# A change to a kernel

A Trainium2 kernel in Tile for eight cores. Each change is traced through the code before it is run; then its result is given, and at the end why.

## The inputs

From the reference program:

~~~python
D_MODEL = 1024
BATCH = 1
SEQ = 512
DEPTH = 2
D_FF = 2816
LRU_WIDTH = 1024
LRU_HEADS = 4
LRU_HEAD_DIM = LRU_WIDTH // LRU_HEADS
LRU_CONV = 4
LRU_PAD = (2, 1)
LRU_C = 8.0
SC_WIDTH = 512
SC_CONV = 3
SC_PAD = (1, 1)
SGU_WIDTH = 512
SGU_HEADS = 4
SGU_HEAD_DIM = SGU_WIDTH // SGU_HEADS
CHUNK = 128
N_BRANCH = 3
EPS = 1e-6
_PART = (LRU_WIDTH, LRU_WIDTH, SC_WIDTH, SC_WIDTH, SC_WIDTH,
         SGU_WIDTH, SGU_WIDTH, N_BRANCH * D_MODEL)
D_IN = sum(_PART)
SPLIT_POINTS = tuple(int(p) for p in np.cumsum(_PART)[:-1])
kernel_name = "hybrid_rglru_shortconv_sgu_encoder"
_first_inputs = setup_float32
_narrow_inputs = setup_float32
~~~

The reference program's inputs, by name, type and shape, before any split over the cores:

~~~text
x: bfloat16 [1, 512, 1024]
ffn1_pre_g: bfloat16 [2, 1024]
ffn1_w_gate: bfloat16 [2, 1024, 2816]
ffn1_w_up: bfloat16 [2, 1024, 2816]
ffn1_w_down: bfloat16 [2, 2816, 1024]
ffn1_post_g: bfloat16 [2, 1024]
mix_pre_g: bfloat16 [2, 1024]
w_in: bfloat16 [2, 1024, 7680]
lru_conv_w: bfloat16 [2, 4, 1024]
lru_conv_b: bfloat16 [2, 1024]
lru_wa: bfloat16 [2, 2, 4, 256, 256]
lru_ba: bfloat16 [2, 2, 1024]
lru_wx: bfloat16 [2, 2, 4, 256, 256]
lru_bx: bfloat16 [2, 2, 1024]
lru_lambda: bfloat16 [2, 2, 1024]
lru_w_out: bfloat16 [2, 1024, 1024]
sc_conv_w: bfloat16 [2, 3, 512]
sc_w_out: bfloat16 [2, 512, 1024]
sgu_ln_g: bfloat16 [2, 512]
sgu_ln_b: bfloat16 [2, 512]
sgu_w_s: bfloat16 [2, 4, 128, 128]
sgu_b: bfloat16 [2, 4, 128]
sgu_w_out: bfloat16 [2, 512, 1024]
w_o: bfloat16 [2, 1024, 1024]
mix_post_g: bfloat16 [2, 1024]
ffn2_pre_g: bfloat16 [2, 1024]
ffn2_w_gate: bfloat16 [2, 1024, 2816]
ffn2_w_up: bfloat16 [2, 1024, 2816]
ffn2_w_down: bfloat16 [2, 2816, 1024]
ffn2_post_g: bfloat16 [2, 1024]
~~~

## The kernel

This version passes the check below.

~~~python
from concourse import mybir
import concourse.bass as bass
from concourse.masks import make_identity
FP = mybir.dt.float32
BF = mybir.dt.bfloat16
I32 = mybir.dt.int32
A = mybir.AluOpType
AF = mybir.ActivationFunctionType
AX = mybir.AxisListType.X
CORES = ("core_a", "core_b", "hbm")
GROUPS = [list(range(8))]
L, D, F, S = 2, 1024, 2816, 512
FS = F // 8
NCH, CH = 4, 128
T = CH // 8
EPS = 1e-6
def input_shard_spec():
    return {
        "ffn1_w_gate": (None, None, CORES),
        "ffn1_w_up": (None, None, CORES),
        "ffn1_w_down": (None, CORES, None),
        "ffn2_w_gate": (None, None, CORES),
        "ffn2_w_up": (None, None, CORES),
        "ffn2_w_down": (None, CORES, None),
        "lru_wa": (None, None, ("core_a", "core_b"), None, "hbm"),
        "lru_wx": (None, None, ("core_a", "core_b"), None, "hbm"),
        "lru_ba": (None, None, CORES),
        "lru_bx": (None, None, CORES),
        "lru_lambda": (None, None, CORES),
        "lru_w_out": (None, None, CORES),
        "sc_conv_w": (None, None, CORES),
        "sc_w_out": (None, None, CORES),
        "sgu_ln_g": (None, CORES),
        "sgu_ln_b": (None, CORES),
        "sgu_w_s": (None, ("core_a", "core_b"), None, None),
        "sgu_b": (None, ("core_a", "core_b"), None),
        "sgu_w_out": (None, None, CORES),
        "w_o": (None, CORES, None),
    }
def kernel(tc, ins, outs):
    nc = tc.nc
    V, SC, PE, GP, SY = nc.vector, nc.scalar, nc.tensor, nc.gpsimd, nc.sync
    pid = SY.partition_id()
    out = outs[0]
    with (
        tc.sbuf_pool(name="const", bufs=1) as cst,
        tc.sbuf_pool(name="wts", bufs=2) as wp,
        tc.sbuf_pool(name="act", bufs=1) as ap,
        tc.sbuf_pool(name="tmp", bufs=2) as tp,
        tc.psum_pool(name="ps", bufs=7) as ps,
        tc.psum_pool(name="pss", bufs=1) as pss,
    ):
        def bank(dt=FP, n=512):
            return ps.tile([128, n], dt, name="bank", tag="bank")
        x_in = []
        for c in range(NCH):
            t = ap.tile([128, D], BF, name=f"xin{c}", tag=f"recv{c}")
            SY.dma_start(out=t[:], in_=ins["x"][0, c * CH:(c + 1) * CH, :])
            x_in.append(t)
        xown = ap.tile([NCH * T, D], BF, name="xown", tag="xc")
        for c in range(NCH):
            SY.dma_start(out=xown[c * T:(c + 1) * T, :], in_=ins["x"][0, bass.ds(pid * T + c * CH, T), :])
        ident = cst.tile([128, 128], BF, name="ident")
        make_identity(nc, ident[:])
        ones = cst.tile([128, 128], BF, name="ones")
        V.memset(ones[:], 1.0 / D)
        one_row = cst.tile([1, 128], BF, name="one_row")
        V.memset(one_row[:], 1.0)
        gains = {}
        for n, mul in (("ffn1_pre_g", 1.0), ("ffn1_post_g", 0.5), ("mix_pre_g", 1.0), ("mix_post_g", 1.0),
                       ("ffn2_pre_g", 1.0), ("ffn2_post_g", 0.5)):
            raw = cst.tile([128, L, 8], BF, name=n + "_b")
            SC.dma_start(out=raw[:], in_=ins[n][:, :].rearrange("l (p k) -> p l k", p=128))
            if mul != 1.0:
                g = cst.tile([128, L, 8], FP, name=n)
                V.tensor_scalar(out=g[:], in0=raw[:], scalar1=mul, scalar2=None, op0=A.mult)
                raw = g
            gains[n] = raw
        def ffn_weights(l, which):
            wg = wp.tile([128, 8, 384], BF, name="wg", tag="wg")
            wu = wp.tile([128, 8, 384], BF, name="wu", tag="wu")
            wd = wp.tile([128, 3, D], BF, name="wd", tag="wd")
            for w, n in ((wg, "gate"), (wu, "up")):
                GP.memset(w[:, :, FS:384], 0.0)
                src = ins[f"{which}_w_{n}"][l].rearrange("(p k) f -> p k f", p=128)
                for h in range(2):
                    SY.dma_start(out=w[:, 4 * h:4 * h + 4, 0:FS], in_=src[:, 4 * h:4 * h + 4, :])
            GP.memset(wd[96:128, 2, :], 0.0)
            src = ins[f"{which}_w_down"][l]
            SY.dma_start(out=wd[:, 0:2, :], in_=src[0:256, :].rearrange("(j p) d -> p j d", p=128))
            SY.dma_start(out=wd[0:96, 2, :], in_=src[256:352, :])
            return wg, wu, wd
        OWN, OTH = pid * 128, (pid // 2) * 256 + (1 - pid % 2) * 128
        small = {}
        def load_small():
            with nc.allow_non_contiguous_dma(reason="small per-channel parameters"):
                t = cst.tile([128, L, 4, 2], BF, name="convw")
                for l in range(L):
                    for j, off in ((0, OWN), (1, OTH)):
                        SY.dma_start(out=t[:, l, :, j], in_=ins["lru_conv_w"][l][:, bass.ds(off, 128)].rearrange("k c -> c k"))
                small["convw"] = t
                t = cst.tile([128, L, 2], BF, name="convb")
                for j, off in ((0, OWN), (1, OTH)):
                    SY.dma_start(out=t[:, :, j], in_=ins["lru_conv_b"][:, bass.ds(off, 128)].rearrange("l c -> c l"))
                small["convb"] = t
                for n in ("lru_ba", "lru_bx", "lru_lambda"):
                    t = cst.tile([128, L, 2], BF, name=n)
                    SC.dma_start(out=t[:], in_=ins[n][:, :, :].rearrange("l r c -> c l r"))
                    small[n] = t
                t = cst.tile([128, L, 3], BF, name="scw")
                V.memset(t[:], 0.0)
                SC.dma_start(out=t[0:64], in_=ins["sc_conv_w"][:, :, :].rearrange("l k c -> c l k"))
                small["scw"] = t
            for n in ("sgu_ln_g", "sgu_ln_b"):
                t = cst.tile([128, L, 64], BF, name=n)
                SC.dma_start(out=t[:], in_=ins[n][:, :].partition_broadcast(128))
                small[n] = t
            t = cst.tile([128, L, 128], BF, name="wsr")
            SC.dma_start(out=t[:], in_=ins["sgu_w_s"][:, 0].rearrange("l p q -> p l q"))
            wst = cst.tile([128, L, 128], BF, name="wst")
            for l in range(L):
                pt = bank(BF, 128)
                PE.transpose(pt[:], t[:, l, :], ident[:])
                V.tensor_copy(out=wst[:, l, :], in_=pt[:])
            small["wst"] = wst
            t = cst.tile([1, L, 128], BF, name="sgub")
            SC.dma_start(out=t[:], in_=ins["sgu_b"][:, :, :].rearrange("l o p -> o l p"))
            small["sgub"] = t
            hb = cst.tile([128, 2, L, 2], FP, name="hb")
            V.tensor_scalar(out=hb[:, 0], in0=small["lru_ba"][:], scalar1=0.5, scalar2=None, op0=A.mult)
            V.tensor_scalar(out=hb[:, 1], in0=small["lru_bx"][:], scalar1=0.5, scalar2=None, op0=A.mult)
            small["hb"] = hb
            hc = cst.tile([128, 2, L, 2], FP, name="hc")
            sp = cst.tile([128, L, 2], FP, name="sp")
            SC.activation(sp[:], small["lru_lambda"][:], AF.Softplus, scale=-1.0)
            V.tensor_scalar(out=hc[:, 0], in0=sp[:], scalar1=4.0, scalar2=None, op0=A.mult)
            V.tensor_scalar(out=hc[:, 1], in0=sp[:], scalar1=-4.0, scalar2=None, op0=A.mult)
            small["hc"] = hc
            cb = cst.tile([128, L, 2], FP, name="cb")
            V.tensor_copy(out=cb[:], in_=small["convb"][:])
            small["cb"] = cb
            for l in range(L):
                dg = cst.tile([128, 2, 4, 128], BF, name=f"diag{l}")
                for j in range(2):
                    for k in range(4):
                        V.tensor_scalar(out=dg[:, j, k, :], in0=ident[:], scalar1=small["convw"][:, l, k, j:j + 1],
                                        scalar2=None, op0=A.mult)
                small[f"diag{l}"] = dg
                ds = cst.tile([128, 3, 128], BF, name=f"sdiag{l}")
                for k in range(3):
                    V.tensor_scalar(out=ds[:, k, :], in0=ident[:], scalar1=small["scw"][:, l, k:k + 1],
                                    scalar2=None, op0=A.mult)
                small[f"sdiag{l}"] = ds
        def mix_weights(l):
            src = ins["w_in"][l].rearrange("(p k) c -> p k c", p=128)
            w = {}
            def cols(name, parts):
                t = wp.tile([128, 8, 128], BF, name=name, tag=name)
                o = 0
                for off, n in parts:
                    SY.dma_start(out=t[:, :, o:o + n], in_=src[:, :, bass.ds(off, n)])
                    o += n
                w[name] = t
            cols("wx0", [(OWN + 1024, 128)])
            cols("wx1", [(OTH + 1024, 128)])
            cols("wP", [(pid * 64 + 2048, 64), (pid * 64 + 3584, 64)])
            cols("wQ", [(pid * 64 + 2560, 64), (pid * 64 + 4096, 64)])
            cols("wR", [(pid * 64 + 3072, 128)])
            cols("wG", [(OWN, 128)])
            t = wp.tile([128, 2, 2, 2, 128], BF, name="wrx", tag="wrx")
            for i, n in enumerate(("lru_wa", "lru_wx")):
                for r in range(2):
                    for kk, off in ((0, (pid % 2) * 128), (1, (1 - pid % 2) * 128)):
                        SY.dma_start(out=t[:, i, r, kk, :], in_=ins[n][l, r, 0][bass.ds(off, 128), :])
            w["wrx"] = t
            for b in range(3):
                cols(f"wm{b}", [(OWN + 4608 + b * 1024, 128)])
            t = wp.tile([128, 8, 128], BF, name="wla", tag="wla")
            SY.dma_start(out=t[:], in_=ins["lru_w_out"][l].rearrange("(r p) d -> p r d", p=128))
            w["wla"] = t
            t = wp.tile([128, 8, 128], BF, name="wbc", tag="wbc")
            SY.dma_start(out=t[0:64], in_=ins["sc_w_out"][l].rearrange("(r p) d -> p r d", p=64))
            SY.dma_start(out=t[64:128], in_=ins["sgu_w_out"][l].rearrange("(r p) d -> p r d", p=64))
            w["wbc"] = t
            t = wp.tile([128, D], BF, name="wo", tag="wo")
            SY.dma_start(out=t[:], in_=ins["w_o"][l])
            w["wo"] = t
            return w
        def rsqrt(x, n, tag):
            y = tp.tile([128, n], FP, name="rs_y", tag=f"rs_y{tag}")
            t = tp.tile([128, n], FP, name="rs_t", tag=f"rs_t{tag}")
            V.tensor_scalar(out=y[:].bitcast(I32), in0=x.bitcast(I32), scalar1=-0.5, scalar2=1597463007.0,
                            op0=A.mult, op1=A.add)
            for _ in range(2):
                V.scalar_tensor_tensor(out=t[:], in0=y[:], scalar=-0.5, in1=y[:], op0=A.mult, op1=A.mult)
                V.tensor_tensor(out=t[:], in0=t[:], in1=x, op=A.mult)
                V.scalar_tensor_tensor(out=y[:], in0=t[:], scalar=1.5, in1=y[:], op0=A.add, op1=A.mult)
            return y
        def bcast_tok(g):
            return g.unsqueeze(2).to_broadcast([128, 8, T])
        def exchange(kind, dst, src, stream, **kw):
            with tc.collective(replica_groups=GROUPS, shared_outs=[dst], sems=1, stream=stream) as cc:
                (recv,) = cc.sems
                n = cc.remote_dma_broadcast_einops(dst, src, remote_sem=recv, **kw)
                cc.wait_inc(recv, n, acquire=[dst])
        def mean_sq(v, tag):
            sq = tp.tile([128, 8, T], BF, name="sq", tag="sq" + tag)
            SC.activation(sq[:], v, AF.Square)
            ms = pss.tile([128, T], FP, name="ms", tag="ms")
            for k in range(8):
                PE.matmul(ms[:], lhsT=ones[:], rhs=sq[:, k, :], start=k == 0, stop=k == 7)
            xs = tp.tile([128, T], FP, name="msx", tag="msx" + tag)
            V.tensor_scalar(out=xs[:], in0=ms[:], scalar1=EPS, scalar2=None, op0=A.add)
            return rsqrt(xs[:], T, tag)
        xT = [None] * NCH
        def spread(c, acc, scale):
            send = ap.tile([128, 8, 8, T], BF, name=f"send{c}", tag=f"send{c}")
            recv = ap.tile([128, 8, 8 * T], BF, name=f"recv{c}", tag=f"recv{c}")
            for h in range(2):
                dst = send[:, :, 4 * h:4 * h + 4, :].rearrange("p s k t -> p k s t")
                srcp = acc[h][:].rearrange("p (k s t) -> p k s t", k=4, s=8)
                if h == 0:
                    SC.activation(dst, srcp, AF.Identity, scale=scale)
                else:
                    V.tensor_scalar(out=dst, in0=srcp, scalar1=scale, scalar2=None, op0=A.mult)
            exchange("a2a", recv[:], send[:].rearrange("p s k t -> p s (k t)"), f"c{c}", rearrange="R p S f -> S p R f")
            f = tp.tile([128, 8, T], FP, name="fsum", tag="fsum")
            V.tensor_reduce(out=f[:].rearrange("p k t -> p (k t)"), in_=recv[:].rearrange("p r f -> p f r"), op=A.add, axis=AX)
            return f
        def residual(c, f, gpost, gnext):
            rs = mean_sq(f[:], "a")
            sg = tp.tile([128, 8, T], FP, name="sg", tag="sg")
            V.tensor_tensor(out=sg[:], in0=f[:], in1=bcast_tok(gpost), op=A.mult)
            V.tensor_tensor(out=sg[:], in0=sg[:], in1=rs[:].unsqueeze(1).to_broadcast([128, 8, T]), op=A.mult)
            xn = ap.tile([128, 8, T], FP, name=f"xT{c}", tag=f"xT{c}", bufs=2)
            V.tensor_tensor(out=xn[:], in0=sg[:], in1=xT[c], op=A.add)
            xT[c] = xn[:]
            mine = ap.tile([128, 8, T], BF, name=f"mine{c}", tag=f"mine{c}")
            if gnext is None:
                V.tensor_copy(out=mine[:], in_=xn[:])
                pt = bank(BF, 1024)
                for k in range(8):
                    PE.transpose(pt[0:T, k * 128:(k + 1) * 128], mine[:, k, :], ident[:])
                row = ap.tile([T, D], BF, name=f"row{c}", tag=f"send{c}")
                SC.copy(row[:].rearrange("t (m k) -> t k m", k=8), pt[0:T, :].rearrange("t (k m) -> t k m", k=8))
                fin = ap.tile([T, 8, D], BF, name=f"fin{c}", tag="big", bufs=2)
                exchange("ag", fin[:], row[:], f"c{c}", repeat="R p f -> S p R f")
                SY.dma_start(out=out[0, c * CH:(c + 1) * CH, :].rearrange("(r t) d -> t r d", r=8), in_=fin[:])
                return None
            rs = mean_sq(xn[:], "b")
            xg = tp.tile([128, 8, T], FP, name="xg", tag="xg")
            V.tensor_tensor(out=xg[:], in0=xn[:], in1=bcast_tok(gnext), op=A.mult)
            V.tensor_tensor(out=mine[:], in0=xg[:], in1=rs[:].unsqueeze(1).to_broadcast([128, 8, T]), op=A.mult)
            every = ap.tile([128, 8, 8, T], BF, name=f"every{c}", tag=f"every{c}")
            exchange("ag", every[:].rearrange("p r k t -> p r (k t)"), mine[:].rearrange("p k t -> p (k t)"), f"c{c}",
                     repeat="R p f -> S p R f")
            return every
        def ffn(xn, w):
            wg, wu, wd = w
            pg, pu = bank(), bank()
            for p, wt in ((pg, wg), (pu, wu)):
                for j in range(3):
                    for k in range(8):
                        PE.matmul(p[:, j * CH:(j + 1) * CH], lhsT=wt[:, k, j * 128:(j + 1) * 128], rhs=xn[:, :, k, :],
                                  start=k == 0, stop=k == 7)
            sg = tp.tile([128, 3 * CH], BF, name="silu", tag="silu")
            SC.activation(sg[:], pg[:, 0:3 * CH], AF.Silu)
            h = tp.tile([128, 3, CH], BF, name="hT", tag="hT")
            V.tensor_tensor(out=h[:].rearrange("p j t -> p (j t)"), in0=pu[:, 0:3 * CH], in1=sg[:], op=A.mult)
            acc = (bank(), bank())
            for dt in range(8):
                for j in range(3):
                    PE.matmul(acc[dt // 4][:, (dt % 4) * CH:(dt % 4 + 1) * CH],
                              lhsT=wd[:, j, :].rearrange("p (m k) -> p k m", k=8)[:, dt, :], rhs=h[:, j, :],
                              start=j == 0, stop=j == 2)
            return acc
        def mixer(l, xn, w):
            xl = ap.tile([128, 2, S + 3], BF, name="xl", tag="xl")
            GP.memset(xl[:, :, 0:2], 0.0)
            GP.memset(xl[:, :, S + 2:S + 3], 0.0)
            gg = ap.tile([128, S], BF, name="gg", tag="gg")
            Pt = ap.tile([128, S], BF, name="Pt", tag="Pt")
            Qt = ap.tile([128, S], BF, name="Qt", tag="Qt")
            cx = ap.tile([128, S + 2], BF, name="cx", tag="cx")
            GP.memset(cx[:], 0.0)
            th = ap.tile([128, 3, S], BF, name="th", tag="th")
            vt = ap.tile([128, NCH, 64], FP, name="vt", tag="vt")
            st = ap.tile([128, NCH, 2], FP, name="st", tag="st")
            for c in range(NCH):
                s0, s1 = c * CH, (c + 1) * CH
                def proj(p, j, wn):
                    for k in range(8):
                        PE.matmul(p[:, j * CH:(j + 1) * CH], lhsT=w[wn][:, k, :], rhs=xn[c][:, :, k, :],
                                  start=k == 0, stop=k == 7)
                px = bank()
                proj(px, 0, "wx0")
                proj(px, 1, "wx1")
                V.tensor_copy(out=xl[:, :, 2 + s0:2 + s1], in_=px[:, 0:2 * CH].rearrange("p (j t) -> p j t", j=2))
                pg = bank()
                for j, n in enumerate(("wQ", "wP", "wR", "wG")):
                    proj(pg, j, n)
                SC.activation(Qt[64:128, s0:s1], pg[64:128, 0:CH], AF.Gelu_apprx_tanh)
                SC.activation(Pt[64:128, s0:s1], pg[64:128, CH:2 * CH], AF.Gelu_apprx_tanh)
                SC.activation(gg[:, s0:s1], pg[:, 3 * CH:4 * CH], AF.Gelu_apprx_tanh)
                V.tensor_copy(out=Qt[0:64, s0:s1], in_=pg[0:64, 0:CH])
                V.tensor_copy(out=Pt[0:64, s0:s1], in_=pg[0:64, CH:2 * CH])
                V.tensor_tensor(out=cx[0:64, 1 + s0:1 + s1], in0=pg[0:64, 2 * CH:3 * CH], in1=Qt[0:64, s0:s1], op=A.mult)
                pv = bank(BF, 128)
                PE.transpose(pv[:], Qt[:, s0:s1], ident[:])
                SC.activation(vt[:, c, :], pv[:, 64:128], AF.Identity, accum_out=st[:, c, 0:1])
                junk = tp.tile([128, 64], FP, name="junk", tag="junk")
                SC.activation(junk[:], vt[:, c, :], AF.Square, accum_out=st[:, c, 1:2])
                pm = bank()
                for b in range(3):
                    proj(pm, b, f"wm{b}")
                SC.activation(th[:, :, s0:s1], pm[:, 0:3 * CH].rearrange("p (b t) -> p b t", b=3), AF.Tanh, scale=0.5)
            stg = ap.tile([128, 8, NCH * 2], FP, name="stg", tag="stg")
            exchange("ag", stg[:], st[:].rearrange("p c s -> p (c s)"), "st", repeat="R p f -> S p R f")
            sm = tp.tile([128, NCH, 2], FP, name="sm", tag="sm")
            V.tensor_reduce(out=sm[:].rearrange("p c s -> p (c s)"), in_=stg[:].rearrange("p r f -> p f r"), op=A.add, axis=AX)
            V.tensor_scalar(out=sm[:], in0=sm[:], scalar1=1.0 / 512, scalar2=None, op0=A.mult)
            var = tp.tile([128, NCH], FP, name="var", tag="var")
            V.scalar_tensor_tensor(out=var[:], in0=sm[:, :, 0], scalar=-1.0, in1=sm[:, :, 0], op0=A.mult, op1=A.mult)
            V.tensor_tensor(out=var[:], in0=var[:], in1=sm[:, :, 1], op=A.add)
            V.tensor_scalar(out=var[:], in0=var[:], scalar1=0.0, scalar2=EPS, op0=A.max, op1=A.add)
            rs = rsqrt(var[:], NCH, "v")
            for c in range(NCH):
                V.tensor_scalar(out=vt[:, c, :], in0=vt[:, c, :], scalar1=sm[:, c, 0:1], scalar2=rs[:, c:c + 1],
                                op0=A.subtract, op1=A.mult)
            V.tensor_tensor(out=vt[:], in0=vt[:], in1=small["sgu_ln_g"][:, l].unsqueeze(1).to_broadcast([128, NCH, 64]), op=A.mult)
            vn = ap.tile([128, NCH, 128], BF, name="vn", tag="vn")
            GP.memset(vn[:, :, 0:64], 0.0)
            V.tensor_tensor(out=vn[:, :, 64:128], in0=vt[:], in1=small["sgu_ln_b"][:, l].unsqueeze(1).to_broadcast([128, NCH, 64]), op=A.add)
            pbc = ap.tile([128, S], BF, name="pbc", tag="pbc")
            pmx = bank()
            for c in range(NCH):
                PE.matmul(pmx[:, c * CH:(c + 1) * CH], lhsT=vn[:, c, :], rhs=small["wst"][:, l, :], start=True, stop=False)
                PE.matmul(pmx[:, c * CH:(c + 1) * CH], lhsT=one_row[:], rhs=small["sgub"][:, l, :], start=False, stop=True)
            V.tensor_tensor(out=pbc[64:128, :], in0=pmx[64:128, :], in1=Pt[64:128, :], op=A.mult)
            psc = bank()
            for k in range(3):
                PE.matmul(psc[:], lhsT=small[f"sdiag{l}"][:, k, :], rhs=cx[:, k:k + S], start=k == 0, stop=k == 2)
            V.tensor_tensor(out=pbc[0:64, :], in0=psc[0:64, :], in1=Pt[0:64, :], op=A.mult)
            pbcg = ap.tile([128, 8, S], BF, name="pbcg", tag="big", bufs=2)
            exchange("ag", pbcg[:], pbc[:], "bc", repeat="R p f -> S p R f")
            xc = ap.tile([128, 2, S], BF, name="xc", tag="xc")
            for j in range(2):
                pc = bank()
                for k in range(4):
                    PE.matmul(pc[:], lhsT=small[f"diag{l}"][:, j, k, :], rhs=xl[:, j, k:k + S], start=k == 0, stop=k == 3)
                SC.activation(xc[:, j, :], pc[:], AF.Identity, bias=small["cb"][:, l, j:j + 1])
            hs = []
            for r in range(2):
                zs = []
                for i in range(2):
                    pz = bank()
                    for kk in range(2):
                        PE.matmul(pz[:], lhsT=w["wrx"][:, i, r, kk, :], rhs=xc[:, kk, :], start=kk == 0, stop=kk == 1)
                    zt = tp.tile([128, S], FP, name="zt", tag=f"zt{i}")
                    SC.activation(zt[:], pz[:], AF.Tanh, scale=0.5, bias=small["hb"][:, i, l, r:r + 1])
                    zs.append(zt)
                ta, ti = zs
                at = tp.tile([128, S], FP, name="at", tag="at")
                SC.activation(at[:], ta[:], AF.Exp, scale=small["hc"][:, 1, l, r:r + 1], bias=small["hc"][:, 1, l, r:r + 1])
                tt = tp.tile([128, S], FP, name="tt", tag="tt")
                SC.activation(tt[:], ta[:], AF.Tanh, scale=small["hc"][:, 0, l, r:r + 1], bias=small["hc"][:, 0, l, r:r + 1])
                a2 = tp.tile([128, S], FP, name="a2", tag="a2")
                V.tensor_tensor(out=a2[:], in0=at[:], in1=at[:], op=A.mult)
                V.scalar_tensor_tensor(out=a2[:], in0=a2[:], scalar=1.0, in1=tt[:], op0=A.add, op1=A.mult)
                SC.activation(tt[:], a2[:], AF.Sqrt, scale=0.25)
                V.scalar_tensor_tensor(out=ti[:], in0=ti[:], scalar=1.0, in1=xc[:, 0, :], op0=A.add, op1=A.mult)
                V.tensor_tensor(out=ti[:], in0=ti[:], in1=tt[:], op=A.mult)
                h = tp.tile([128, S], FP, name="h", tag="h")
                o = slice(None) if r == 0 else slice(None, None, -1)
                V.tensor_tensor_scan(h[:, o], at[:, o], ti[:, o], 0.0, A.mult, A.add)
                hs.append(h)
            V.tensor_tensor(out=hs[0][:], in0=hs[0][:], in1=hs[1][:], op=A.add)
            pa = ap.tile([128, S], BF, name="pa", tag="pa")
            V.tensor_tensor(out=pa[:], in0=hs[0][:], in1=gg[:], op=A.mult)
            pag = ap.tile([128, 8, S], BF, name="pag", tag="big", bufs=2)
            exchange("ag", pag[:], pa[:], "a", repeat="R p f -> S p R f")
            yb, yc, ya = bank(), bank(), bank()
            for k in range(8):
                PE.matmul(yb[:], lhsT=w["wbc"][0:64, k, :], rhs=pbcg[0:64, k, :], start=k == 0, stop=k == 7)
            for k in range(8):
                PE.matmul(yc[:], lhsT=w["wbc"][64:128, k, :], rhs=pbcg[64:128, k, :], start=k == 0, stop=k == 7)
            for k in range(8):
                PE.matmul(ya[:], lhsT=w["wla"][:, k, :], rhs=pag[:, k, :], start=k == 0, stop=k == 7)
            mb = tp.tile([128, S], FP, name="mb", tag="zt0")
            mc = tp.tile([128, S], FP, name="mc", tag="zt1")
            V.scalar_tensor_tensor(out=mb[:], in0=th[:, 1, :], scalar=1.0, in1=yb[:], op0=A.add, op1=A.mult)
            V.scalar_tensor_tensor(out=mc[:], in0=th[:, 2, :], scalar=1.0, in1=yc[:], op0=A.add, op1=A.mult)
            V.tensor_tensor(out=mb[:], in0=mb[:], in1=mc[:], op=A.add)
            mm = ap.tile([128, S], BF, name="mm", tag="mm")
            ma = tp.tile([128, S], FP, name="ma", tag="a2")
            V.scalar_tensor_tensor(out=ma[:], in0=th[:, 0, :], scalar=1.0, in1=ya[:], op0=A.add, op1=A.mult)
            V.tensor_tensor(out=mm[:], in0=ma[:], in1=mb[:], op=A.add)
            res = []
            for c in range(NCH):
                acc = (bank(), bank())
                for dt in range(8):
                    PE.matmul(acc[dt // 4][:, (dt % 4) * CH:(dt % 4 + 1) * CH],
                              lhsT=w["wo"][:].rearrange("p (m k) -> p k m", k=8)[:, dt, :],
                              rhs=mm[:, c * CH:(c + 1) * CH], start=True, stop=True)
                res.append(spread(c, acc, 0.5))
            return res
        wf = ffn_weights(0, "ffn1")
        xn = []
        pT = bank(BF, 1024)
        for k in range(8):
            PE.transpose(pT[:, k * 64:(k + 1) * 64], xown[:].rearrange("t (m k) -> t k m", k=8)[:, k, :], ident[0:64, 0:64])
        for c in range(NCH):
            t = ap.tile([128, 8, T], FP, name=f"xT{c}", tag=f"xT{c}", bufs=2)
            V.tensor_copy(out=t[:], in_=pT[:, 0:512].rearrange("p (k c t) -> p k c t", k=8, c=NCH)[:, :, c, :])
            xT[c] = t[:]
        ss = cst.tile([128, NCH], FP, name="ss")
        for c in range(NCH):
            junk = tp.tile([128, D], BF, name="junkx", tag="at")
            SC.activation(junk[:], x_in[c][:], AF.Square, accum_out=ss[:, c:c + 1])
            V.tensor_scalar(out=ss[:, c:c + 1], in0=ss[:, c:c + 1], scalar1=1.0 / D, scalar2=EPS, op0=A.mult, op1=A.add)
            rs = rsqrt(ss[:, c:c + 1], 1, "x")
            xs = tp.tile([128, D], BF, name="xs", tag="tt")
            V.tensor_scalar(out=xs[:], in0=x_in[c][:], scalar1=rs[:], scalar2=None, op0=A.mult)
            pt = bank(BF, 1024)
            for k in range(8):
                PE.transpose(pt[:, k * 128:(k + 1) * 128], xs[:].rearrange("t (m k) -> t k m", k=8)[:, k, :], ident[:])
            every = ap.tile([128, 8, 8, T], BF, name=f"every{c}", tag=f"every{c}")
            for k in range(8):
                V.tensor_scalar(out=every[:, :, k, :], in0=pt[:, k * 128:(k + 1) * 128].rearrange("p (r t) -> p r t", r=8),
                                scalar1=gains["ffn1_pre_g"][:, 0, k:k + 1], scalar2=None, op0=A.mult)
            xn.append(every)
        for l in range(L):
            if l == 0:
                wm = mix_weights(0)
                load_small()
            nxt = []
            for c in range(NCH):
                f = spread(c, ffn(xn[c], wf), 1.0)
                nxt.append(residual(c, f, gains["ffn1_post_g"][:, l, :], gains["mix_pre_g"][:, l, :]))
            xn = nxt
            wf = ffn_weights(l, "ffn2")
            fs = mixer(l, xn, wm)
            xn = [residual(c, fs[c], gains["mix_post_g"][:, l, :], gains["ffn2_pre_g"][:, l, :]) for c in range(NCH)]
            if l + 1 < L:
                wm = mix_weights(l + 1)
                wf2 = ffn_weights(l + 1, "ffn1")
            nxt = []
            for c in range(NCH):
                f = spread(c, ffn(xn[c], wf), 1.0)
                nxt.append(residual(c, f, gains["ffn2_post_g"][:, l, :], gains["ffn1_pre_g"][:, l + 1, :] if l + 1 < L else None))
            xn = nxt
            if l + 1 < L:
                wf = wf2
~~~

## The check

Each version is built for the chip and then run in the instruction-level simulator with its race detector on. The run must end, and the outputs must be finite and agree with the reference within bounds. A version can fail by a data race, a semaphore race, a deadlock, NaN or inf, wrong values, a read of memory that it has not written, or a refusal by the build. The simulator fills memory that was never written with NaN and refuses most reads of bytes that still belong to an earlier tile. Tile gives a tile its slot at its first write; tiles of one tag take their slots in the order in which the code first writes them, while other ready work may be reordered; a deadlock over slots is found when the kernel is built. The race detector takes semaphore waits and drains, with what follows from them, as order. Queue order serves between TensorE's matmuls and transposes, except in the row-tile case below; on another engine it does not order a compute instruction's write after an earlier compute instruction's read, whatever the distance. It also counts as data races, when nothing orders them, two engines on one PSUM bank and 32-partition quadrant, reads included; two matmuls from different row tiles of one tiling mode into one bank and quadrant; and two Pool instructions in which different Q7 cores both read or both write the same 16 partitions, the cores being counted from each operand's start partition. A wait on an engine's compute instruction covers its earlier compute instructions. Most reads of SBUF or PSUM bytes last written under another tensor's name are refused, padding included.

## Change 1, to the kernel above

~~~diff
--- before.py
+++ after.py
@@ -14,6 +14,7 @@
 NCH, CH = 4, 128
 T = CH // 8
 EPS = 1e-6
+PACE = 2200
 def input_shard_spec():
     return {
         "ffn1_w_gate": (None, None, CORES),
@@ -52,14 +53,44 @@
     ):
         def bank(dt=FP, n=512):
             return ps.tile([128, n], dt, name="bank", tag="bank")
+        pending = []
+        meter = [0]
+        def load(*args, **kw):
+            pending.append((args, kw))
+        def release(after=None):
+            args, kw = pending.pop(0)
+            d = SY.dma_start(*args, **kw)
+            if after is not None:
+                tc.add_manual_dep(d.ins, after.ins.name, mybir.DependencyInfo(mybir.DependencyClass.Sync, mybir.DependencyReason.DATA),
+                                  reason="weight loads keep pace with the matmuls")
+        def need(*tiles):
+            names = {t[:].tensor.name for t in tiles}
+            last = max((i for i, (a, kw) in enumerate(pending) if kw["out"].tensor.name in names), default=-1)
+            for _ in range(last + 1):
+                release()
+        def flush():
+            while pending:
+                release()
+        def pace(inst, columns):
+            meter[0] += columns
+            while meter[0] >= PACE:
+                meter[0] -= PACE
+                if pending:
+                    release(inst)
+        def group(dst, pairs):
+            n = len(pairs)
+            for i, (lhsT, rhs) in enumerate(pairs):
+                inst = PE.matmul(dst, lhsT=lhsT, rhs=rhs, start=i == 0, stop=i == n - 1)
+            cols = 1
+            for d in dst.shape[1:]:
+                cols *= d
+            pace(inst, cols * n)
         x_in = []
         for c in range(NCH):
             t = ap.tile([128, D], BF, name=f"xin{c}", tag=f"recv{c}")
-            SY.dma_start(out=t[:], in_=ins["x"][0, c * CH:(c + 1) * CH, :])
             x_in.append(t)
-        xown = ap.tile([NCH * T, D], BF, name="xown", tag="xc")
-        for c in range(NCH):
-            SY.dma_start(out=xown[c * T:(c + 1) * T, :], in_=ins["x"][0, bass.ds(pid * T + c * CH, T), :])
+        def load_x(c):
+            load(out=x_in[c][:], in_=ins["x"][0, c * CH:(c + 1) * CH, :])
         ident = cst.tile([128, 128], BF, name="ident")
         make_identity(nc, ident[:])
         ones = cst.tile([128, 128], BF, name="ones")
@@ -76,6 +107,11 @@
                 V.tensor_scalar(out=g[:], in0=raw[:], scalar1=mul, scalar2=None, op0=A.mult)
                 raw = g
             gains[n] = raw
+            if n == "ffn1_pre_g":
+                gain_f = {}
+                g = cst.tile([128, L, 8], FP, name=n + "_f")
+                V.tensor_copy(out=g[:], in_=raw[:])
+                gain_f[n] = g
         def ffn_weights(l, which):
             wg = wp.tile([128, 8, 384], BF, name="wg", tag="wg")
             wu = wp.tile([128, 8, 384], BF, name="wu", tag="wu")
@@ -84,11 +120,12 @@
                 GP.memset(w[:, :, FS:384], 0.0)
                 src = ins[f"{which}_w_{n}"][l].rearrange("(p k) f -> p k f", p=128)
                 for h in range(2):
-                    SY.dma_start(out=w[:, 4 * h:4 * h + 4, 0:FS], in_=src[:, 4 * h:4 * h + 4, :])
+                    load(out=w[:, 4 * h:4 * h + 4, 0:FS], in_=src[:, 4 * h:4 * h + 4, :])
             GP.memset(wd[96:128, 2, :], 0.0)
             src = ins[f"{which}_w_down"][l]
-            SY.dma_start(out=wd[:, 0:2, :], in_=src[0:256, :].rearrange("(j p) d -> p j d", p=128))
-            SY.dma_start(out=wd[0:96, 2, :], in_=src[256:352, :])
+            for j in range(2):
+                load(out=wd[:, j, :], in_=src[j * 128:(j + 1) * 128, :])
+            load(out=wd[0:96, 2, :], in_=src[256:352, :])
             return wg, wu, wd
         OWN, OTH = pid * 128, (pid // 2) * 256 + (1 - pid % 2) * 128
         small = {}
@@ -158,7 +195,8 @@
                 t = wp.tile([128, 8, 128], BF, name=name, tag=name)
                 o = 0
                 for off, n in parts:
-                    SY.dma_start(out=t[:, :, o:o + n], in_=src[:, :, bass.ds(off, n)])
+                    for k in range(0, 8, 512 // n):
+                        load(out=t[:, k:k + 512 // n, o:o + n], in_=src[:, k:k + 512 // n, bass.ds(off, n)])
                     o += n
                 w[name] = t
             cols("wx0", [(OWN + 1024, 128)])
@@ -171,19 +209,20 @@
             for i, n in enumerate(("lru_wa", "lru_wx")):
                 for r in range(2):
                     for kk, off in ((0, (pid % 2) * 128), (1, (1 - pid % 2) * 128)):
-                        SY.dma_start(out=t[:, i, r, kk, :], in_=ins[n][l, r, 0][bass.ds(off, 128), :])
+                        load(out=t[:, i, r, kk, :], in_=ins[n][l, r, 0][bass.ds(off, 128), :])
             w["wrx"] = t
             for b in range(3):
                 cols(f"wm{b}", [(OWN + 4608 + b * 1024, 128)])
             t = wp.tile([128, 8, 128], BF, name="wla", tag="wla")
-            SY.dma_start(out=t[:], in_=ins["lru_w_out"][l].rearrange("(r p) d -> p r d", p=128))
+            for h in range(2):
+                load(out=t[:, 4 * h:4 * h + 4, :], in_=ins["lru_w_out"][l][h * 512:(h + 1) * 512].rearrange("(r p) d -> p r d", p=128))
             w["wla"] = t
             t = wp.tile([128, 8, 128], BF, name="wbc", tag="wbc")
-            SY.dma_start(out=t[0:64], in_=ins["sc_w_out"][l].rearrange("(r p) d -> p r d", p=64))
-            SY.dma_start(out=t[64:128], in_=ins["sgu_w_out"][l].rearrange("(r p) d -> p r d", p=64))
+            load(out=t[0:64], in_=ins["sc_w_out"][l].rearrange("(r p) d -> p r d", p=64))
+            load(out=t[64:128], in_=ins["sgu_w_out"][l].rearrange("(r p) d -> p r d", p=64))
             w["wbc"] = t
             t = wp.tile([128, D], BF, name="wo", tag="wo")
-            SY.dma_start(out=t[:], in_=ins["w_o"][l])
+            load(out=t[:], in_=ins["w_o"][l])
             w["wo"] = t
             return w
         def rsqrt(x, n, tag):
@@ -259,20 +298,18 @@
             wg, wu, wd = w
             pg, pu = bank(), bank()
             for p, wt in ((pg, wg), (pu, wu)):
+                need(wt)
                 for j in range(3):
-                    for k in range(8):
-                        PE.matmul(p[:, j * CH:(j + 1) * CH], lhsT=wt[:, k, j * 128:(j + 1) * 128], rhs=xn[:, :, k, :],
-                                  start=k == 0, stop=k == 7)
+                    group(p[:, j * CH:(j + 1) * CH], [(wt[:, k, j * 128:(j + 1) * 128], xn[:, :, k, :]) for k in range(8)])
             sg = tp.tile([128, 3 * CH], BF, name="silu", tag="silu")
             SC.activation(sg[:], pg[:, 0:3 * CH], AF.Silu)
             h = tp.tile([128, 3, CH], BF, name="hT", tag="hT")
             V.tensor_tensor(out=h[:].rearrange("p j t -> p (j t)"), in0=pu[:, 0:3 * CH], in1=sg[:], op=A.mult)
             acc = (bank(), bank())
+            need(wd)
             for dt in range(8):
-                for j in range(3):
-                    PE.matmul(acc[dt // 4][:, (dt % 4) * CH:(dt % 4 + 1) * CH],
-                              lhsT=wd[:, j, :].rearrange("p (m k) -> p k m", k=8)[:, dt, :], rhs=h[:, j, :],
-                              start=j == 0, stop=j == 2)
+                group(acc[dt // 4][:, (dt % 4) * CH:(dt % 4 + 1) * CH],
+                      [(wd[:, j, :].rearrange("p (m k) -> p k m", k=8)[:, dt, :], h[:, j, :]) for j in range(3)])
             return acc
         def mixer(l, xn, w):
             xl = ap.tile([128, 2, S + 3], BF, name="xl", tag="xl")
@@ -289,9 +326,8 @@
             for c in range(NCH):
                 s0, s1 = c * CH, (c + 1) * CH
                 def proj(p, j, wn):
-                    for k in range(8):
-                        PE.matmul(p[:, j * CH:(j + 1) * CH], lhsT=w[wn][:, k, :], rhs=xn[c][:, :, k, :],
-                                  start=k == 0, stop=k == 7)
+                    need(w[wn])
+                    group(p[:, j * CH:(j + 1) * CH], [(w[wn][:, k, :], xn[c][:, :, k, :]) for k in range(8)])
                 px = bank()
                 proj(px, 0, "wx0")
                 proj(px, 1, "wx1")
@@ -346,46 +382,49 @@
             xc = ap.tile([128, 2, S], BF, name="xc", tag="xc")
             for j in range(2):
                 pc = bank()
-                for k in range(4):
-                    PE.matmul(pc[:], lhsT=small[f"diag{l}"][:, j, k, :], rhs=xl[:, j, k:k + S], start=k == 0, stop=k == 3)
+                group(pc[:], [(small[f"diag{l}"][:, j, k, :], xl[:, j, k:k + S]) for k in range(4)])
                 SC.activation(xc[:, j, :], pc[:], AF.Identity, bias=small["cb"][:, l, j:j + 1])
-            hs = []
+            need(w["wrx"])
+            zt = {}
+            for i in range(2):
+                for r in range(2):
+                    pz = bank()
+                    group(pz[:], [(w["wrx"][:, i, r, kk, :], xc[:, kk, :]) for kk in range(2)])
+                    t = tp.tile([128, S], FP, name="zt", tag=f"zt{i}")
+                    SC.activation(t[:], pz[:], AF.Tanh, scale=0.5, bias=small["hb"][:, i, l, r:r + 1])
+                    zt[i, r] = t
+            at, tt, a2, hs = [], [], [], []
             for r in range(2):
-                zs = []
-                for i in range(2):
-                    pz = bank()
-                    for kk in range(2):
-                        PE.matmul(pz[:], lhsT=w["wrx"][:, i, r, kk, :], rhs=xc[:, kk, :], start=kk == 0, stop=kk == 1)
-                    zt = tp.tile([128, S], FP, name="zt", tag=f"zt{i}")
-                    SC.activation(zt[:], pz[:], AF.Tanh, scale=0.5, bias=small["hb"][:, i, l, r:r + 1])
-                    zs.append(zt)
-                ta, ti = zs
-                at = tp.tile([128, S], FP, name="at", tag="at")
-                SC.activation(at[:], ta[:], AF.Exp, scale=small["hc"][:, 1, l, r:r + 1], bias=small["hc"][:, 1, l, r:r + 1])
-                tt = tp.tile([128, S], FP, name="tt", tag="tt")
-                SC.activation(tt[:], ta[:], AF.Tanh, scale=small["hc"][:, 0, l, r:r + 1], bias=small["hc"][:, 0, l, r:r + 1])
-                a2 = tp.tile([128, S], FP, name="a2", tag="a2")
-                V.tensor_tensor(out=a2[:], in0=at[:], in1=at[:], op=A.mult)
-                V.scalar_tensor_tensor(out=a2[:], in0=a2[:], scalar=1.0, in1=tt[:], op0=A.add, op1=A.mult)
-                SC.activation(tt[:], a2[:], AF.Sqrt, scale=0.25)
+                t = tp.tile([128, S], FP, name="at", tag="at")
+                SC.activation(t[:], zt[0, r][:], AF.Exp, scale=small["hc"][:, 1, l, r:r + 1], bias=small["hc"][:, 1, l, r:r + 1])
+                at.append(t)
+                t = tp.tile([128, S], FP, name="tt", tag="tt")
+                SC.activation(t[:], zt[0, r][:], AF.Tanh, scale=small["hc"][:, 0, l, r:r + 1], bias=small["hc"][:, 0, l, r:r + 1])
+                tt.append(t)
+            for r in range(2):
+                t = tp.tile([128, S], FP, name="a2", tag="a2")
+                V.tensor_tensor(out=t[:], in0=at[r][:], in1=at[r][:], op=A.mult)
+                V.scalar_tensor_tensor(out=t[:], in0=t[:], scalar=1.0, in1=tt[r][:], op0=A.add, op1=A.mult)
+                a2.append(t)
+            for r in range(2):
+                SC.activation(tt[r][:], a2[r][:], AF.Sqrt, scale=0.25)
+                ti = zt[1, r]
                 V.scalar_tensor_tensor(out=ti[:], in0=ti[:], scalar=1.0, in1=xc[:, 0, :], op0=A.add, op1=A.mult)
-                V.tensor_tensor(out=ti[:], in0=ti[:], in1=tt[:], op=A.mult)
+                V.tensor_tensor(out=ti[:], in0=ti[:], in1=tt[r][:], op=A.mult)
                 h = tp.tile([128, S], FP, name="h", tag="h")
                 o = slice(None) if r == 0 else slice(None, None, -1)
-                V.tensor_tensor_scan(h[:, o], at[:, o], ti[:, o], 0.0, A.mult, A.add)
+                V.tensor_tensor_scan(h[:, o], at[r][:, o], ti[:, o], 0.0, A.mult, A.add)
                 hs.append(h)
             V.tensor_tensor(out=hs[0][:], in0=hs[0][:], in1=hs[1][:], op=A.add)
             pa = ap.tile([128, S], BF, name="pa", tag="pa")
             V.tensor_tensor(out=pa[:], in0=hs[0][:], in1=gg[:], op=A.mult)
             pag = ap.tile([128, 8, S], BF, name="pag", tag="big", bufs=2)
             exchange("ag", pag[:], pa[:], "a", repeat="R p f -> S p R f")
+            need(w["wbc"], w["wla"], w["wo"])
             yb, yc, ya = bank(), bank(), bank()
-            for k in range(8):
-                PE.matmul(yb[:], lhsT=w["wbc"][0:64, k, :], rhs=pbcg[0:64, k, :], start=k == 0, stop=k == 7)
-            for k in range(8):
-                PE.matmul(yc[:], lhsT=w["wbc"][64:128, k, :], rhs=pbcg[64:128, k, :], start=k == 0, stop=k == 7)
-            for k in range(8):
-                PE.matmul(ya[:], lhsT=w["wla"][:, k, :], rhs=pag[:, k, :], start=k == 0, stop=k == 7)
+            group(yb[:], [(w["wbc"][0:64, k, :], pbcg[0:64, k, :]) for k in range(8)])
+            group(yc[:], [(w["wbc"][64:128, k, :], pbcg[64:128, k, :]) for k in range(8)])
+            group(ya[:], [(w["wla"][:, k, :], pag[:, k, :]) for k in range(8)])
             mb = tp.tile([128, S], FP, name="mb", tag="zt0")
             mc = tp.tile([128, S], FP, name="mc", tag="zt1")
             V.scalar_tensor_tensor(out=mb[:], in0=th[:, 1, :], scalar=1.0, in1=yb[:], op0=A.add, op1=A.mult)
@@ -399,20 +438,16 @@
             for c in range(NCH):
                 acc = (bank(), bank())
                 for dt in range(8):
-                    PE.matmul(acc[dt // 4][:, (dt % 4) * CH:(dt % 4 + 1) * CH],
-                              lhsT=w["wo"][:].rearrange("p (m k) -> p k m", k=8)[:, dt, :],
-                              rhs=mm[:, c * CH:(c + 1) * CH], start=True, stop=True)
+                    group(acc[dt // 4][:, (dt % 4) * CH:(dt % 4 + 1) * CH],
+                          [(w["wo"][:].rearrange("p (m k) -> p k m", k=8)[:, dt, :], mm[:, c * CH:(c + 1) * CH])])
                 res.append(spread(c, acc, 0.5))
             return res
+        load_x(0)
         wf = ffn_weights(0, "ffn1")
+        for c in range(1, NCH):
+            pending.insert(2 + 2 * c, ((), dict(out=x_in[c][:], in_=ins["x"][0, c * CH:(c + 1) * CH, :])))
+        flush()
         xn = []
-        pT = bank(BF, 1024)
-        for k in range(8):
-            PE.transpose(pT[:, k * 64:(k + 1) * 64], xown[:].rearrange("t (m k) -> t k m", k=8)[:, k, :], ident[0:64, 0:64])
-        for c in range(NCH):
-            t = ap.tile([128, 8, T], FP, name=f"xT{c}", tag=f"xT{c}", bufs=2)
-            V.tensor_copy(out=t[:], in_=pT[:, 0:512].rearrange("p (k c t) -> p k c t", k=8, c=NCH)[:, :, c, :])
-            xT[c] = t[:]
         ss = cst.tile([128, NCH], FP, name="ss")
         for c in range(NCH):
             junk = tp.tile([128, D], BF, name="junkx", tag="at")
@@ -426,18 +461,37 @@
                 PE.transpose(pt[:, k * 128:(k + 1) * 128], xs[:].rearrange("t (m k) -> t k m", k=8)[:, k, :], ident[:])
             every = ap.tile([128, 8, 8, T], BF, name=f"every{c}", tag=f"every{c}")
             for k in range(8):
-                V.tensor_scalar(out=every[:, :, k, :], in0=pt[:, k * 128:(k + 1) * 128].rearrange("p (r t) -> p r t", r=8),
-                                scalar1=gains["ffn1_pre_g"][:, 0, k:k + 1], scalar2=None, op0=A.mult)
+                src, dst = pt[:, k * 128:(k + 1) * 128].rearrange("p (r t) -> p r t", r=8), every[:, :, k, :]
+                g = gain_f["ffn1_pre_g"][:, 0, k:k + 1]
+                if k % 2:
+                    V.tensor_scalar(out=dst, in0=src, scalar1=g, scalar2=None, op0=A.mult)
+                else:
+                    SC.activation(dst, src, AF.Identity, scale=g)
             xn.append(every)
+        def own_tokens():
+            xown = ap.tile([NCH * T, D], BF, name="xown", tag="xc")
+            for c in range(NCH):
+                SY.dma_start(out=xown[c * T:(c + 1) * T, :], in_=ins["x"][0, bass.ds(pid * T + c * CH, T), :])
+            pT = bank(BF, 1024)
+            for k in range(8):
+                PE.transpose(pT[:, k * 64:(k + 1) * 64], xown[:].rearrange("t (m k) -> t k m", k=8)[:, k, :], ident[0:64, 0:64])
+            for c in range(NCH):
+                t = ap.tile([128, 8, T], FP, name=f"xT{c}", tag=f"xT{c}", bufs=2)
+                V.tensor_copy(out=t[:], in_=pT[:, 0:512].rearrange("p (k c t) -> p k c t", k=8, c=NCH)[:, :, c, :])
+                xT[c] = t[:]
         for l in range(L):
             if l == 0:
                 wm = mix_weights(0)
-                load_small()
             nxt = []
             for c in range(NCH):
-                f = spread(c, ffn(xn[c], wf), 1.0)
+                acc = ffn(xn[c], wf)
+                if l == 0 and c == 0:
+                    own_tokens()
+                f = spread(c, acc, 1.0)
                 nxt.append(residual(c, f, gains["ffn1_post_g"][:, l, :], gains["mix_pre_g"][:, l, :]))
             xn = nxt
+            if l == 0:
+                load_small()
             wf = ffn_weights(l, "ffn2")
             fs = mixer(l, xn, wm)
             xn = [residual(c, fs[c], gains["mix_post_g"][:, l, :], gains["ffn2_pre_g"][:, l, :]) for c in range(NCH)]
~~~

### Trace

1. Hunks in order.
   - `PACE = 2200` is a constant.
   - `pending`, `meter`, `load`, `release`, `need`, `flush`, `pace` and `group` queue loads for the SY queue, with an added edge from some loads to a matmul.
   - `x_in` loads are deferred (tags `recv0..3`), and the `xown` load is moved (tag `xc`).
   - `gain_f` is a new fp32 constant.
   - `ffn_weights` and `mix_weights` queue and split their loads (pool `wts`).
   - `ffn` and `proj` use `need` and `group`.
   - The mixer's gate section is reordered (tags `zt0`, `zt1`, `at`, `tt`, `a2`, `h`), with `need` before `wrx` and before `wbc`/`wla`/`wo`.
   - The prologue inserts the `x` loads and flushes; scaling is split between ScalarE and VectorE.
   - `own_tokens` runs after the first `ffn`, and `load_small` after the first FFN layer.

2. Prologue queue. `load_x(0)` gives entry 0. `ffn_weights` adds two for `wg`, two for `wu`, and three for `wd`, so 8 entries. The inserts go to positions 4, 6 and 8, all within the list. Each inserted entry is `((), dict(out=..., in_=...))`, which `release` unpacks as it does the others. `flush()` empties the queue before `SC.activation(junk[:], x_in[c][:], ...)` is written, so every `x_in` read has its writer ahead of it in the code.

3. Does any weight read come before its load in the code?
   - `need` takes the last queued entry whose `out` tensor name matches and releases everything up to it.
   - `ffn` has `need(wt)` before each of the two projections and `need(wd)` before the down product.
   - `proj` has `need(w[wn])`, which covers `wx0`, `wx1`, `wQ`, `wP`, `wR`, `wG` and `wm0..2`. `wrx` has its own, and `need(w["wbc"], w["wla"], w["wo"])` stands before their reads.
   - That is all 12 mixer weights and all three FFN weights. If two layers' tiles share a name, `need` releases more than necessary, never less.

4. Do the split loads cover the same bytes?
   - For n=128, `512 // n` is 4: k = 0 and 4, slices 0:4 and 4:8. For n=64 it is 8, so one load 0:8; the offsets o are 0 and 64 in `wP` and `wQ`.
   - `wla`: rows 0..511 give r = 0..3 into `t[:, 0:4]`, rows 512..1023 give r = 4..7.
   - `wd`: j=0 and j=1 take 128 rows each, then 96 rows into partitions 0..95; the GpSimd memset still zeroes 96..127 of j=2.
   - No byte is missing.

5. Pacing by hand. A gate group in `ffn` is 8 × 128 = 1024 columns: the meter goes 1024, 2048, then 3072, so the third group releases one load and leaves 872. One chunk is 6 × 1024 + 8 × 384 = 9216, about four releases. Over four chunks that is 36864 / 2200, i.e. 16 of the 31 entries of `mix_weights(0)`. The rest go in the mixer by `need` or later paces. In layer 1 the last FFN's `need(wd)` takes the final entries, so nothing required stays queued.

6. Can the added edge form a cycle? `tc.add_manual_dep(d.ins, after.ins.name, ...)` makes the DMA depend on a matmul already written. That matmul reads tiles whose loads were written earlier still, by step 3. Every edge points backwards in the code. A DMA blocked on SY holds later SY entries, and none of those feeds the earlier matmul. All eight cores run the same program, and `exchange` writes each send before the wait that counts it, so a cross-core wait does not close this into a ring.

7. Slots of `wts`, bufs=2. `wg` is first written by its GpSimd memset, in the order ffn1/0, ffn2/0, ffn1/1, ffn2/1. The third needs ffn1/0 finished, and all its reads lie before the mixer of layer 0. The fourth needs ffn2/0 finished, also earlier in the code. Mixer tags have two tiles in all. The queue is FIFO, so `wx0` of layer 0 precedes that of layer 1. No slot wait faces forward.

8. Gate section. The loop runs i outside r: `zt0` gets r=0,1 and `zt1` gets r=0,1, two slots each. `at`, `tt`, `a2` and `h` hold two tiles each, equal to bufs=2, and all are live at once without a third. The third users are `mb`, `mc` and `ma`; `zt[0, r]` was last read by the `tt` activation, and `zt[1, r]` and `a2[r]` are finished by the scan and the Sqrt. Would Sqrt overwrite `tt[r]` too early? `a2[r]` reads it in the previous loop, and Tile tracks that dependency. The indices `zt[0, r]` and `zt[1, r]` match the old `ta` and `ti`, so the values agree.

9. ScalarE and VectorE now both read one `pt` bank: k even on ScalarE, odd on VectorE, all partitions. The Trainium skill says two engines on one bank and quadrant collide, reads included. Tile's bank tracker serializes any same-bank pair of two engines within a tensor, and `pt` is one tensor; that orders them. Both outputs go to SBUF as bf16, reads from PSUM may be bf16, and the scale is an fp32 `[128,1]` slice of `gain_f`, written by `V.tensor_copy(out=g[:], in_=raw[:])` in the pass where `raw` holds `ffn1_pre_g`. Result: scaling as before.

10. `own_tokens`. It is called after `ffn(xn[0], wf)`, before the `spread` and `residual` of c=0. `residual` reads `xT[c]`, set in this call for all four c. Live banks then: `pg`, `pu`, two of `acc`, and `pT`, five of seven; `acc` is read afterwards by `spread`, which does not wait on `pT`. `xown` is the first writer of tag `xc`; the mixer's `xc` is second and takes 2048 bytes likewise. All 512 columns of `pT` that are copied are written by eight 64-column transposes.

11. `load_small` now follows FFN 1 of layer 0. Its products (`wst`, `diag`, `sdiag`, `hb`, `hc`, `cb`, `sgub`, the layer-norm rows) are read only in `mixer`, called after it. Its two `pt` banks are evacuated at once.

12. Space, in bytes per partition with 32-byte padding.
    - `wts`: 45056 × 2 = 90112.
    - `act`: 79200, of which `big` is 2 × 16384.
    - `tmp`: 16704 × 2 = 33408.
    - `const`: 9120, plus 64 for `ffn1_pre_g_f`, gives 9184.
    - Total 211904, against about 212,800, leaves about 900. The growth of 64 fits, unless a helper outside the printed code takes more.

13. Accumulation and row tiles. `group` keeps start on the first and stop on the last matmul; groups within a bank still run one after another. The 64-row `yb` and `yc` keep separate banks. `inst` is the last matmul of the group, so the paced edge waits on a finished group.

14. Weighing. No step produced a fault. The riskiest new access is a weight tile read while its loads still sit in `pending`; `for _ in range(last + 1): release()` closes it at every consumer. Remaining doubt lies in the manual edge's acceptance by the builder and in the thin space margin. The forecast is that the version will pass.

Verdict before the run: it passes the check (chance of passing: 83 in 100).

### Result

The version passed the check.

## Why change 1 passed

A near version read memory that it had not written, or went out of bounds:

~~~text
concourse.bass_interp.WorkerFailure: Worker process crashed during simulation: 1 (exit code 1), 3 (exit code 1), 4 (exit code 1), 5 (exit code 1), 6 (exit code 1), 7 (exit code 1), 8 (exit code 1)
Worker 1 raised RuntimeError: Attempt to read data for sbuf tensor wm0_298 (id: 53) accessed memory that's uninitialized
(The other workers' errors are in this exception's `raised`, and on stderr.)
~~~

From that version to this one:

~~~diff
--- before.py
+++ after.py
@@ -64,4 +64,9 @@
                 tc.add_manual_dep(d.ins, after.ins.name, mybir.DependencyInfo(mybir.DependencyClass.Sync, mybir.DependencyReason.DATA),
                                   reason="weight loads keep pace with the matmuls")
+        def need(*tiles):
+            names = {t[:].tensor.name for t in tiles}
+            last = max((i for i, (a, kw) in enumerate(pending) if kw["out"].tensor.name in names), default=-1)
+            for _ in range(last + 1):
+                release()
         def flush():
             while pending:
@@ -294,4 +299,5 @@
             pg, pu = bank(), bank()
             for p, wt in ((pg, wg), (pu, wu)):
+                need(wt)
                 for j in range(3):
                     group(p[:, j * CH:(j + 1) * CH], [(wt[:, k, j * 128:(j + 1) * 128], xn[:, :, k, :]) for k in range(8)])
@@ -301,4 +307,5 @@
             V.tensor_tensor(out=h[:].rearrange("p j t -> p (j t)"), in0=pu[:, 0:3 * CH], in1=sg[:], op=A.mult)
             acc = (bank(), bank())
+            need(wd)
             for dt in range(8):
                 group(acc[dt // 4][:, (dt % 4) * CH:(dt % 4 + 1) * CH],
@@ -320,4 +327,5 @@
                 s0, s1 = c * CH, (c + 1) * CH
                 def proj(p, j, wn):
+                    need(w[wn])
                     group(p[:, j * CH:(j + 1) * CH], [(w[wn][:, k, :], xn[c][:, :, k, :]) for k in range(8)])
                 px = bank()
@@ -377,4 +385,5 @@
                 group(pc[:], [(small[f"diag{l}"][:, j, k, :], xl[:, j, k:k + S]) for k in range(4)])
                 SC.activation(xc[:, j, :], pc[:], AF.Identity, bias=small["cb"][:, l, j:j + 1])
+            need(w["wrx"])
             zt = {}
             for i in range(2):
@@ -412,4 +421,5 @@
             pag = ap.tile([128, 8, S], BF, name="pag", tag="big", bufs=2)
             exchange("ag", pag[:], pa[:], "a", repeat="R p f -> S p R f")
+            need(w["wbc"], w["wla"], w["wo"])
             yb, yc, ya = bank(), bank(), bank()
             group(yb[:], [(w["wbc"][0:64, k, :], pbcg[0:64, k, :]) for k in range(8)])
~~~

The risk is that `load` only queues a DMA. A matmul written before its `release` reads a tile with no writer, so Tile has nothing to order. This rule comes from the code and the message.

In the near version only `pace` released mixer entries before the layer-0 mixer; the prologue's `flush()` came before they were queued. FFN1 accumulates 4 × 9216 = 36864 columns: 16 releases, remainder 1664. The queue of 31 mixer entries runs `wx0`, `wx1`, `wP`, `wQ`, `wR`, `wG` (12), `wrx` (8), then `wm0` as entries 21 and 22. In the mixer's first chunk, six projections precede `wm0` and add 6144, so 7808 gives three more: 19 released. `wm0` is still pending when `proj(pm, b, f"wm{b}")` is written, which matches the message's `wm0_298`.

`need(w[wn])` in `proj` releases everything queued up to the tile's last entry before the group is written. The match is by tensor name and the queue is FIFO, so both halves of `wm0` go out ahead of the matmul, and Tile then orders it after them. The other weight consumers have a `need` too, except that the prologue loads are already emptied by `flush()`.

The releases made by `need` pass no `after`, so they add no manual edge; the edges that `pace` adds point to a matmul written earlier, so they close no cycle.

On a chip. No chip run of this version is shown, and a pass in the simulator leaves that open.

The trace in hindsight. Step 3 decided it: every weight consumer is preceded by a `need`, and step 14 names the pending tile as the riskiest access. Two statements are false. Step 3: "all 12 mixer weights"; the code makes 13 (nine from `cols`, then `wrx`, `wla`, `wbc`, `wo`). Step 5: "the last FFN's need(wd) takes the final entries"; the seven `ffn2` loads queued in layer 1 are gone earlier, since the mixer's 61440 columns yield at least 27 releases, so that `need` finds nothing. The byte total 211904 recounts. The run settles step 14's doubts over the builder's acceptance of the manual edge and over space.

To carry over. When loads are deferred into a queue and issued at a pace set by other work, count for each consumer how many entries have been released where it is written, and find the line that forces the remainder out before the first read.
